# A change to a kernel

A Trainium2 kernel in raw Bass. Each change is traced through the code before it is run; then its result is given, and at the end why.

## The inputs

From the reference program:

~~~python
D_MODEL = 1024
BATCH = 1
SEQ = 256
DEPTH = 2
RET_HEADS = 4
RET_DK = 64
RET_DV = 64
RET_CHUNK = 128
ROPE_BASE = 10000.0
RWKV_HEADS = 6
RWKV_HEAD = 64
RWKV_W = RWKV_HEADS * RWKV_HEAD
DECAY_LORA = 64
AAA_LORA = 64
GATE_LORA = 128
RWKV_GN_EPS = 64e-5
GLA_HEADS = 4
GLA_DK = 48
GLA_DV = 96
GLA_GATE_LORA = 16
GLA_GATE_NORMALIZER = 16.0
GLA_CHUNK = 64
D_MIX = RET_HEADS * RET_DV + RWKV_W + GLA_HEADS * GLA_DV
PEER_HEADS = 8
PEER_NKEYS = 128
PEER_NEXPERTS = PEER_NKEYS * PEER_NKEYS
PEER_QDIM = 256
PEER_QHALF = PEER_QDIM // 2
PEER_TOPK = 16
PEER_BLOCK = 128
NORM_EPS = 1e-6
HEAD_NORM_EPS = 1e-5
RET_SIZES = (RET_HEADS * RET_DK, RET_HEADS * RET_DK, RET_HEADS * RET_DV, RET_HEADS * RET_DV)
RWKV_SIZES = (RWKV_W, RWKV_W, RWKV_W, DECAY_LORA, AAA_LORA, GATE_LORA)
GLA_SIZES = (GLA_HEADS * GLA_DK, GLA_HEADS * GLA_DK, GLA_HEADS * GLA_DV, GLA_GATE_LORA, GLA_HEADS * GLA_DV)
GROUP_SIZES = (sum(RET_SIZES), sum(RWKV_SIZES), sum(GLA_SIZES))
def setup_inputs(seed: int = 0) -> dict:
    key = jax.random.key(seed)
    ks = iter(jax.random.split(key, 32))
    nrm = lambda shape, scale: jax.random.normal(next(ks), shape, jnp.float32) * scale
    L = DEPTH
    return {
        "x": nrm((BATCH, SEQ, D_MODEL), 1.0),
        "norm_mix": 1.0 + nrm((L, D_MODEL), 0.02),
        "norm_ffn": 1.0 + nrm((L, D_MODEL), 0.02),
        "norm_final": 1.0 + nrm((D_MODEL,), 0.02),
        "w_in": nrm((L, D_MODEL, D_IN), D_MODEL ** -0.5),
        "w_out": nrm((L, D_MIX, D_MODEL), D_MIX ** -0.5),
        "rwkv_mu": jax.random.uniform(next(ks), (L, sum(RWKV_SIZES)), jnp.float32),
        "rwkv_w_up": nrm((L, DECAY_LORA, RWKV_W), 0.5 * DECAY_LORA ** -0.5),
        "rwkv_w_bias": jax.random.uniform(next(ks), (L, RWKV_W), jnp.float32, -6.0, 1.0),
        "rwkv_a_up": nrm((L, AAA_LORA, RWKV_W), AAA_LORA ** -0.5),
        "rwkv_a_bias": nrm((L, RWKV_W), 0.5),
        "rwkv_g_up": nrm((L, GATE_LORA, RWKV_W), GATE_LORA ** -0.5),
        "rwkv_k_k": 0.85 + nrm((L, RWKV_W), 0.1),
        "rwkv_k_a": 1.0 + nrm((L, RWKV_W), 0.1),
        "rwkv_r_k": nrm((L, RWKV_HEADS, RWKV_HEAD), 0.1),
        "rwkv_ln_w": 1.0 + nrm((L, RWKV_W), 0.02),
        "rwkv_ln_b": nrm((L, RWKV_W), 0.02),
        "gla_gk_up": nrm((L, GLA_GATE_LORA, GLA_HEADS * GLA_DK), GLA_GATE_LORA ** -0.5),
        "gla_gk_bias": nrm((L, GLA_HEADS * GLA_DK), 0.5),
        "gla_norm_w": 1.0 + nrm((L, GLA_HEADS * GLA_DV), 0.02),
        "peer_w_q": nrm((L, D_MODEL, PEER_HEADS * PEER_QDIM), D_MODEL ** -0.5),
        "peer_sub_keys": nrm((L, PEER_HEADS, 2, PEER_NKEYS, PEER_QHALF), PEER_QHALF ** -0.5),
        "peer_u": nrm((L, PEER_NEXPERTS, D_MODEL), D_MODEL ** -0.5),
        "peer_v": nrm((L, PEER_NEXPERTS, D_MODEL), PEER_TOPK ** -0.5),
    }
def setup_inputs(seed=0):
    import zlib
    import numpy as np
    out = dict(_drawn_inputs(seed))
    spreads = {}
    factors = {'norm_final': 9.046,
     'rwkv_ln_w': 2.903,
     'rwkv_ln_b': 3.049,
     'gla_norm_w': 2.971,
     'norm_ffn': 3.118}
    for name, (base, spread) in spreads.items():
        noise = np.random.default_rng([zlib.crc32(name.encode()), seed]).standard_normal(out[name].shape)
        drawn = base * np.exp(spread * noise) if base else spread * noise
        out[name] = __import__('jax').numpy.asarray(drawn.astype(out[name].dtype))
    for name, factor in factors.items():
        out[name] = (out[name] * factor).astype(out[name].dtype)
    return out
~~~

## The kernel

This version passes the check below. Parts that the changes do not touch are left out, as marked.

~~~python
from contextlib import ExitStack
import numpy as np
import concourse.bass as bass
from concourse import mybir
F32 = mybir.dt.float32
F32R = mybir.dt.float32r
U32 = mybir.dt.uint32
F16 = mybir.dt.float16
I32 = mybir.dt.int32
ALU = mybir.AluOpType
ACT = mybir.ActivationFunctionType
AX = mybir.AxisListType
# ... lines 13 to 30 left out
N_BODY, EXP_BODY, FREE, QB = 32, 7, 9, 10
N_QUAD = S // 4
ONES = 5
LATE = 4 * QB
# ... lines 35 to 62 left out
def trunk(nc, x_in, w_in, w_out, cols, small, rows, norm_final, w_q, keys, u_t, v_t, const, xconst, out):
    with ExitStack() as ctx:
# ... lines 65 to 232 left out
        def freed(n):
            if n in SPLIT:
                return lows_made(SPLIT.index(n), 3)
            return ring_free, n - N_IN + 1
        def group_done(n):
            return w_done, 4 * SPLIT.index(n) + 4
        def u_lows_made(m, j, few):
            if few:
                return (u_lo, 2 * (j - 1) + D_FEW.index(m) + 1) if m in D_FEW else (u_lo_pool, 8 + 6 * (j - 1) + P_MANY.index(m) + 1)
            if m in D_MANY:
                return u_lo, 2 * (FREE - 1) + 6 * (j - FREE) + D_MANY.index(m) + 1
            return u_lo_pool, 8 + 6 * (FREE - 1) + 2 * (j - FREE) + P_FEW.index(m) + 1
        block = ctx.enter_context(nc.Block())
        early = layer_sems[:layer_sems.index(sc_out) + 1]
        @block.sync
        def _(sp):
# ... lines 249 to 259 left out
            for l in range(L):
# ... lines 261 to 285 left out
                for j in range(FREE + 1, N_BODY):
# ... lines 287 to 290 left out
                for i in range(2):
                    sp.wait_ge(*u_lows_made(4 * i + 2, N_BODY - 1, False))
                    sp.wait_ge(*u_lows_made(4 * i + 3, N_BODY - 1, False))
# ... lines 294 to 317 left out
        def _(pe):
# ... lines 319 to 614 left out
            def turn_out(first, last):
                for t in range(NT):
                    for i, c in enumerate(OUT_CHUNKS[first:last]):
                        mm = pe.transpose(PS[:, 2 * t + i // 4, (i % 4) * P:(i % 4 + 1) * P], HN[:, t, c * P:(c + 1) * P], ident)
                    mm.then_inc(ot_done, 1)
            def out_product(i, t, f):
                n = N_IN + i // 2
                pe.wait_ge(ring_landed[n % 2], 16 * (n // 2))
                w = RING[:, n % 2, :].rearrange("p (c n) -> p c n", c=2)
                return pe.matmul(PS[:, 4 + 2 * t + f, :], OT[:, i, t * P:(t + 1) * P], w[:, i % 2, f * 512:(f + 1) * 512],
                                 start=i == 0, stop=i == DC - 1, skip_group_check=True)
            def out_group_used(g):
                pe.wait_ge(res_done, g + 1)
                pe.sem_inc(ring_free, 1)
            def project_out():
                pe.wait_ge(chunk_o_out, 2)
                for i in range(N_EARLY):
                    for t in range(NT if i >= 4 else 1):
                        for f in range(2):
                            mm = out_product(i, t, f)
                    if i in (1, 3):
                        mm.then_inc(res_done, 1)
                        out_group_used(i // 2)
                pe.wait_ge(rwkv_ready, 1)
                turn_out(N_EARLY, DC)
                pe.wait_ge(ot_out, 4)
                for t in range(NT):
                    for f in range(2):
                        mm = out_product(5, t, f)
                mm.then_inc(res_done, 1)
                out_group_used(2)
                for t in range(NT):
                    for f in range(2):
                        out_product(6, t, f)
                        out_product(7, t, f).then_inc(res_done, 1)
                out_group_used(6)
            def queries():
                for g in range(PH):
                    if g >= 4:
                        pe.wait_ge(q_out, g - 3)
                    split_products(N_IN + g, 4 + g % 4, 1 if g == 0 else None)
                pe.wait_ge(keys_landed, 16)
                for t in range(NT):
                    for m in range(4):
                        if t:
                            pe.wait_ge(sc_out, m + 1)
                        pe.wait_ge(q_out, 2 * m + 2 if t == 0 else PH)
                        for i in range(4):
                            b = 4 * m + i
                            mm = pe.matmul(PS[:, m, i * P:(i + 1) * P], QT[:, b, t * P:(t + 1) * P], KEYS[:, b * P:(b + 1) * P],
                                           start=True, stop=True)
                        mm.then_inc(sc_done, 1)
            def turn_sel():
                pe.wait_ge(sel_ready, 1)
                for i, src in enumerate((I1F, I2F, GATE)):
                    for t in range(NT):
                        mm = pe.transpose(PS[:, i, t * P:(t + 1) * P], src[:, t * PH:(t + 1) * PH, :], ident)
                    mm.then_inc(sel_done, 1)
            def u_half(m, j, few):
                e, f = m // 2, m % 2
                first = j is None
                if first:
                    pe.wait_ge(u_lo_pool, m + 1)
                else:
                    pe.wait_ge(*u_lows_made(m, j, few))
                if f == 0:
                    if first and e < 2:
                        pe.wait_ge(q_out, PH)
                    elif first:
                        pe.wait_ge(u_act, e - 1)
                    else:
                        pe.wait_ge(u_act, 4 * j + e - 1)
                w_hi = EH[:, m % 4, :].rearrange("p (c n) -> p c n", c=4)
                w_lo = EL[:, m % 4, :].rearrange("p (c n) -> p c n", c=4)
                o = PS[:, 4 + e % 2, 0:S]
                for c in range(4):
                    d = 4 * f + c
                    pe.matmul(o, w_hi[:, c, :], HTH[:, d, :], start=d == 0, stop=False)
                    pe.matmul(o, w_hi[:, c, :], HTL[:, d, :], start=False, stop=False)
                    mm = pe.matmul(o, w_lo[:, c, :], HTH[:, d, :], start=False, stop=d == DC - 1)
                mm.then_inc(u_done, 1)
            def quad(i, q):
                pe.wait_ge(hot_gate, q + 1)
                pe.wait_ge(quad_out, q + 1)
                for t in range(4):
# ... lines 700 to 711 stand in the diff
                pe.wait_ge(a_lo, 4 * j + e + 1)
                for t in range(NT):
                    o = PS[:, 2 * t + f, :]
                    a_hi_t, a_lo_t = AH[:, e % 2, t * P:(t + 1) * P], AL[:, e % 2, t * P:(t + 1) * P]
                    start = first and e == 0
                    pe.matmul(o, a_hi_t, EH[:, m % 4, :], start=start, stop=False, skip_group_check=True)
                    pe.matmul(o, a_hi_t, EL[:, m % 4, :], start=False, stop=False, skip_group_check=True)
                    mm = pe.matmul(o, a_lo_t, EH[:, m % 4, :], start=False, stop=True, skip_group_check=True)
                mm.then_inc(v_done, 1)
            def v_ending():
                for t in range(NT):
                    for m in range(4, 8):
                        e, f = m // 2, m % 2
                        pe.wait_ge(v_lo, 248 + m + 1)
                        pe.wait_ge(a_lo, 4 * (N_BODY - 1) + e + 1)
                        o = PS[:, 2 * t + f, :]
                        a_hi_t, a_lo_t = AH[:, e % 2, t * P:(t + 1) * P], AL[:, e % 2, t * P:(t + 1) * P]
                        pe.matmul(o, a_hi_t, EH[:, m % 4, :], start=False, stop=False, skip_group_check=True)
                        pe.matmul(o, a_hi_t, EL[:, m % 4, :], start=False, stop=False, skip_group_check=True)
                        mm = pe.matmul(o, a_lo_t, EH[:, m % 4, :], start=False, stop=True, skip_group_check=True)
                        if t == NT - 1:
                            mm.then_inc(v_done, 1)
                        elif m >= 6:
                            mm.then_inc(v_top, 1)
            for l in range(L):
                turn_h(0)
                group(0)
                pe.wait_ge(go, l + 1)
                for g in range(1, 3):
                    group(g)
                lora()
                group(3)
                group(4)
                kk_sums()
                group(5)
                group(6)
                gk_up()
                kk_spread()
                group(7)
                gate_and_bonus()
                group(8)
                v_tok()
                group(9)
                pe.wait_ge(vtok_out, 2)
                level(0, 4)
                group(10, 0)
                pe.wait_ge(gs_out, 1)
                level(1, 4)
                group(10, 1)
                pe.wait_ge(gs_out, 2)
                level(2, 4)
                group(11)
                turn_qk()
                pe.wait_ge(gs_out, 3)
                level(3, 4)
                pe.wait_ge(rot_out, 2)
                scores(0, 6)
                group(12, 0)
                pe.wait_ge(gs_out, 4)
                level(4, 4)
                pe.wait_ge(score_out, 2)
                scores(1, 6)
                group(12, 1)
                pe.wait_ge(gs_out, 5)
                level(5, 4)
                pe.wait_ge(score_out, 4)
                retention_outputs()
                group(13, 0)
                pe.wait_ge(gs_out, 6)
                level(6, 4)
                group(13, 1)
                pe.wait_ge(gs_out, 7)
                level(7, 4)
                group(14, 0)
                pe.wait_ge(gs_out, 8)
                level(8, 4)
                group(14, 1)
                units()
                invert()
                chunks()
                project_out()
                turn_h(1)
                queries()
                for m in range(8):
                    u_half(m, None, True)
                pe.sem_inc(passed, 1)
                with pe.Fori(1, FREE) as j:
                    for m in range(8):
                        u_half(m, j, True)
                for m in range(4):
                    u_half(m, FREE, False)
                turn_sel()
# ... lines 804 to 811 stand in the diff
                    for m in range(8):
                        v_half(m, j, False)
                for m in range(4):
                    v_half(m, N_BODY - 1, False)
                v_ending()
                if l < L - 1:
                    pe.wait_ge(v_done, 256)
                    pe.sem_inc(arrived, 1)
        @block.scalar
        def _(act):
            steps = [0]
            def link(ins):
                steps[0] += 1
                ins.then_inc(act_step, 1)
                act.wait_ge(act_step, steps[0])
            def squares(k, t, f):
                a = 8 * k + 2 * t + f
                act.activation(SQUARES[k][:, t, f * 512:(f + 1) * 512], X[:, t, f * 512:(f + 1) * 512], ACT.Square, accum_out=STAT[:, a:a + 1]).then_inc(sumsq_ready, 1)
            def root(k, t):
                a = 8 * k + 4 + t
                act.wait_ge(rms_ready, NT * k + t + 1)
                act.activation(STAT[:, a:a + 1], STAT[:, a:a + 1], ACT.Sqrt, scale=1.0 / D).then_inc(rstd_ready, 1)
            def root_table():
                act.activation(STAT[:, 62:63], KONST[:, 0:1], ACT.Sqrt)
            def h_split(col, k):
                for c in range(DC):
                    if c % 2 == 0:
                        act.wait_ge(h_turned, 4 * k + c // 2 + 1)
                    act.activation(HTH[:, c, :], PS[:, 4 - 4 * k + c // 2, c % 2 * S:(c % 2 + 1) * S], ACT.Identity, scale=COLS[:, col + c:col + c + 1]).then_inc(h_hi, 1)
            def landed(i):
                n = SPLIT[i]
                if n == 1:
                    act.wait_ge(second_landed, 16 * l + 16)
                else:
                    act.wait_ge(ring_landed[n % 2], 16 * (n // 2))
            def w_high(i, m):
                act.wait_ge(w_done, 4 * i - 3 + m)
                act.copy(EH[:, m, :], RING[:, SPLIT[i] % 2, m * 512:(m + 1) * 512]).then_inc(w_hi, 1)
            def w_split(i):
                landed(i)
                for m in range(4):
                    w_high(i, m)
            def first_split(m):
                act.copy(EH[:, m, :], RING[:, 0, m * 512:(m + 1) * 512]).then_inc(w_hi, 1)
            def w_split_in(g):
                w_split(g)
            def evac_group(g):
                act.wait_ge(*group_done(g))
                ps = PS[:, g % 4, :].rearrange("p (b n) -> p b n", b=2)
                if g < 6:
                    if g == 0:
                        act.wait_ge(zeros_ready, 1)
                    if g >= 2:
                        act.wait_ge(mixed, g - 1)
                    ins = act.copy(RAW[:, g % 2, :, 1:257], ps)
                elif g == 6:
                    ins = act.mul(GQK[:, 0:2, :], ps, float(GDK) ** -0.5)
                elif g == 7:
                    ins = act.copy(GQK[:, 2:4, :], ps)
                elif g < 12:
                    ins = act.copy(ZRET[:, :, (g - 8) * 256:(g - 7) * 256], ps)
                else:
                    ins = act.copy(ZGLA[:, :, (g - 12) * 256:(g - 11) * 256], ps)
                ins.then_inc(proj_out, 1)
            def u_split(m, j, first):
                if m % 4 == 0:
                    act.wait_ge(uring[m // 4], 16 * (j + 1))
                if first and m < 4:
                    act.wait_ge(w_done, 4 * len(SPLIT) - 3 + m)
                else:
                    act.wait_ge(u_done, 8 * j + m - 3)
                act.copy(EH[:, m % 4, :], RING[:, m // 4, (m % 4) * 512:(m % 4 + 1) * 512]).then_inc(u_hi, 1)
            def u_gelu(e, j):
                act.wait_ge(u_done, 8 * j + 2 * e + 2)
                act.activation(ACTS[:, 4 * j + e, :], PS[:, 4 + e % 2, 0:S], ACT.Gelu).then_inc(u_act, 1)
            def u_gelu_late(e, j):
                act.wait_ge(u_done, 8 * j + 2 * e + 2)
                act.wait_ge(u_mul, 4 * (j - QB) + e + 1)
                act.activation(PS[:, 6 + e % 2, 0:S], PS[:, 4 + e % 2, 0:S], ACT.Gelu).then_inc(u_act, 1)
            def u_pair(e, j):
                for m in (2 * e + 4, 2 * e + 5):
                    u_split(m % 8, j + m // 8, False)
            def u_body(j):
                for e in range(4):
                    u_pair(e, j)
                    u_gelu(e, j)
            def ones(at, n):
                act.activation(ACTS[:, at, :], KONST[:, 0:1].unsqueeze(2).broadcast_to([P, n, S]), ACT.Identity, bias=1.0, scale=0.0).then_inc(ones_ready, 1)
            def gate_rows(i, q, first, last):
                if first == 0:
                    act.wait_ge(hot_eq, q + 1)
                for n in range(first, last):
                    gate = (GATET, GATEL)[n // 4][:, bass.ds(4 * q + n % 4, 1)]
                    ins = act.activation(HOT[i][:, 8 + n, :], HOT[i][:, 4 + n % 4, :], ACT.Identity, scale=gate)
                if last == 8:
                    ins.then_inc(hot_gate, 1)
            def u_and_gates(j, quads, last):
                q = 3 * (j - QB)
                def split(m):
                    if m < 8 or not last:
                        u_split(m % 8, j + m // 8, False)
                    else:
                        v_split(m - 8, 0, True)
# ... lines 915 to 942 stand in the diff
                if first and m < 4:
                    act.wait_ge(u_done, 253 + m)
                else:
                    act.wait_ge(v_done, 8 * j + m - 3)
                act.copy(EH[:, m % 4, :], RING[:, m // 4, (m % 4) * 512:(m % 4 + 1) * 512]).then_inc(v_hi, 1)
            def a_split(e, j, first):
                if first and e < 2:
                    if e == 0:
                        act.wait_ge(quad_out, 3 + N_QUAD)
                else:
                    if first and e == 2:
                        act.wait_ge(u_mul, 2 + 128 - LATE)
                    act.wait_ge(v_done, 8 * j + 2 * e - 2)
                act.copy(AH[:, e % 2, :], ACTS[:, 4 * j + e, :]).then_inc(a_hi, 1)
            for t in range(NT):
                act.wait_ge(x_landed[t], 16)
                for f in range(2):
                    squares(0, t, f)
                root(0, t)
            act.wait_ge(first_landed, 32)
            for m in range(4):
                first_split(m)
            for l in range(L):
                steps[0] = 0
                act.wait_ge(first_landed, 32 * l + 32)
                h_split(C_MIX, 0)
                w_split_in(1)
                act.wait_ge(go, l + 1)
                def gates_of_decay():
                    for c in range(CT):
                        o = slice(c % 2 * 256, c % 2 * 256 + 256)
                        act.activation(SIGA[:, c, 0, :], PS[:, 4 + c // 2, o], ACT.Sigmoid, bias=COLS[:, C_WB + c:C_WB + c + 1]).then_inc(sig_ready, 1)
                        act.activation(SIGA[:, c, 1, :], PS[:, 6 + c // 2, o], ACT.Sigmoid, bias=COLS[:, C_AB + c:C_AB + c + 1]).then_inc(sig_ready, 1)
                def decays_of(pairs):
                    for c, k in pairs:
                        n = 16 + 2 * (c * NT + k)
                        act.activation(E1[:, c, k, :], CUM[:, c, k, :], ACT.Exp, scale=LOG_DECAY_SCALE, bias=STAT[:, n:n + 1])
                        act.activation(E2[:, c, k * P:(k + 1) * P], CUM[:, c, k, 1:129], ACT.Exp, scale=-LOG_DECAY_SCALE, bias=STAT[:, n + 1:n + 2])
                all_pairs = [(c, k) for c in range(CT) for k in range(NT)]
                evac_group(0)
                w_split_in(2)
                act.wait_ge(mixed, 1)
                act.activation(FM[:, 1, :], FM[:, 1, :], ACT.Sigmoid).then_inc(sig_ready, 1)
                act.activation(FM[0:64, 0, :], FM[0:64, 0, :], ACT.Tanh).then_inc(tanh_ready, 1)
                evac_group(1)
                w_split_in(3)
                evac_group(2)
                act.wait_ge(lora_done, CT)
                gates_of_decay()
                w_split_in(4)
                evac_group(3)
                act.wait_ge(mixed, 3)
                for c in range(CT):
                    act.activation(BT[:, c, :], FM[:, 2 + c, :], ACT.Identity, scale=COLS[:, C_KK + c:C_KK + c + 1])
                for c in range(CT):
                    ins = act.activation(KKN[:, c, :], FM[:, 2 + c, :], ACT.Square, scale=COLS[:, C_KK + c:C_KK + c + 1])
                ins.then_inc(kksq_ready, 1)
                w_split_in(5)
                evac_group(4)
                w_split_in(6)
                evac_group(5)
                act.wait_ge(kkmax_ready, 1)
                act.activation(HOTX[:, 12:24], HOTX[:, 0:12], ACT.Sqrt).then_inc(kksqrt_ready, 1)
                act.wait_ge(cum_ready, 1)
                decays_of(all_pairs[:3])
                w_split_in(7)
                evac_group(6)
                decays_of(all_pairs[3:])
                act.activation(STAT[:, 28:31], CUM[:, :, 1, 64], ACT.Exp, scale=LOG_DECAY_SCALE).then_inc(exp_ready, 1)
                act.wait_ge(gk_out, 1)
                link(act.activation(GE[:, 0, :, :], GB[:, :, :], ACT.Abs))
                link(act.activation(GE[:, 0, :, :], GE[:, 0, :, :], ACT.Exp, scale=-1.0))
                act.activation(GE[:, 0, :, :], GE[:, 0, :, :], ACT.Ln, bias=1.0).then_inc(gln_ready, 1)
                w_split_in(8)
                evac_group(7)
                for i in range(NT):
                    act.wait_ge(gg_done, i + 1)
                    act.copy(GG[:, i, :], PS[:, 6 + i, 0:390]).then_inc(gg_out, 1)
                w_split_in(9)
                evac_group(8)
# ... lines 1023 to 1153 left out
                for i in range(2):
                    gate_rows(i, i, 0, 8)
                with act.Fori(QB, N_BODY - 2) as j:
                    u_and_gates(j, 3, False)
                u_and_gates(N_BODY - 2, 2, False)
                u_and_gates(N_BODY - 1, 0, True)
# ... lines 1160 to 1188 left out
        def _(dve):
# ... lines 1190 to 1436 left out
            def few_lows(n):
                for _ in range(n):
                    j, m = 1 + few_made[0] // 2, D_FEW[few_made[0] % 2]
                    few_made[0] += 1
                    u_lows(m, j)
# ... lines 1442 to 1487 left out
                        few_lows(1)
                link(ins)
                for u in range(16):
                    ins = dve.max(TOPV[:, u, 8:16], CAND2[:, u, :])
                link(ins)
                for u in range(16):
                    ins = dve.max_index(POS[:, u, 8:16].bitcast(U32), TOPV[:, u, 8:16], CAND2[:, u, :])
                    if u == 3:
                        few_lows(1)
                link(ins)
                link(dve.tensor_tensor(GATE[:, :, :], TOPV[:, :, :], TOPV[:, :, 0:1].broadcast_to([P, 16, 16]), ALU.subtract))
                dve.sem_inc(gdiff_ready, 1)
                at = DECODE[:, 7, :, :]
                dve.tensor_copy(PICK[:, :, :], ROWKEY[:, :, 0:1].broadcast_to([P, 16, 16]))
                link(dve.tensor_copy(at, POS[:, :, :].bitcast(U32)))
                def counted(ins):
                    steps[0] += 1
                    ins.then_inc(dve_step, 1)
                def all_but(n):
                    dve.wait_ge(dve_step, steps[0] - n)
                def overwrite(dst, i, src):
                    counted(dve.copy_predicated(dst[:, :, :], DECODE[:, i % 7, :, :].bitcast(U32), src.broadcast_to([P, 16, 16])))
                for i in range(1, 17):
                    if i < 16:
                        counted(dve.tensor_scalar(DECODE[:, i % 7, :, :], at, float(ROW_AT[i]), None, ALU.is_ge))
                    if i > 1:
                        all_but(1 if i < 16 else 0)
                        overwrite(PICK, i - 1, ROWKEY[:, :, i - 1:i])
                    if i in (1, 8):
                        few_lows(1)
                all_but(0)
                few_lows(1)
                counted(dve.scalar_tensor_tensor(COLN[:, :, :], at, 128.0, PICK[:, :, :], ALU.mult, ALU.subtract))
                counted(dve.tensor_copy(PICKI[:, :, :].bitcast(I32), PICK[:, :, :]))
                all_but(0)
                counted(dve.tensor_copy(at, COLN[:, :, :]))
                counted(dve.tensor_scalar(PICKI[:, :, :].bitcast(I32), PICKI[:, :, :].bitcast(I32), 127, None, ALU.bitwise_and))
                all_but(0)
                counted(dve.tensor_copy(I1F[:, :, :], PICKI[:, :, :].bitcast(I32)))
                for i in range(1, 17):
                    if i < 16:
                        counted(dve.tensor_scalar(DECODE[:, i % 7, :, :], at, 128.0 * (i - 1), None, ALU.is_gt))
                    if i > 1:
                        all_but(1 if i < 16 else 0)
                        overwrite(I2F, i - 1, x[:, :, 1, i - 1:i])
                    if i in (2, 9):
                        few_lows(1)
                all_but(0)
                few_lows(1)
            def gates():
                dve.wait_ge(gexp_ready, 1)
                link(dve.tensor_reduce(STAT[:, 16:32], GATE[:, :, :], AX.X, ALU.add))
                link(dve.reciprocal(STAT[:, 32:48], STAT[:, 16:32]))
                link(dve.tensor_tensor(GATE[:, :, :], GATE[:, :, :], STAT[:, 32:48].unsqueeze(2).broadcast_to([P, 16, 16]), ALU.mult))
                dve.sem_inc(sel_ready, 1)
            def u_lows(m, j):
                dve.wait_ge(u_hi, 8 * j + m + 1)
                dve.tensor_tensor(EL[:, m % 4, :], RING[:, m // 4, (m % 4) * 512:(m % 4 + 1) * 512], EH[:, m % 4, :].bitcast(F32), ALU.subtract).then_inc(u_lo, 1)
            def v_lows(m, j):
                dve.wait_ge(v_hi, 8 * j + m + 1)
                dve.tensor_tensor(EL[:, m % 4, :], RING[:, m // 4, (m % 4) * 512:(m % 4 + 1) * 512], EH[:, m % 4, :].bitcast(F32), ALU.subtract).then_inc(v_lo, 1)
            def a_lows(e, j):
                dve.wait_ge(a_hi, 4 * j + e + 1)
                dve.tensor_tensor(AL[:, e % 2, :], ACTS[:, 4 * j + e, :], AH[:, e % 2, :].bitcast(F32), ALU.subtract).then_inc(a_lo, 1)
            def hots(i, q, first):
                if not first:
                    dve.wait_ge(quad_done, q - 2)
                dve.tensor_tensor(HOT[i][:, 0:8, :], IOTAH.unsqueeze(1).broadcast_to([P, 8, P]),
                                  IDXQ[:, bass.ds(q, 1), :].rearrange("p a m -> p (a m)").unsqueeze(2).broadcast_to([P, 8, P]), ALU.is_equal).then_inc(hot_eq, 1)
            def gated(i, q, multiplied):
                dve.wait_ge(quad_done, q + 1)
                dve.wait_ge(u_mul, 2 + multiplied)
                a = ACTS[:, :, bass.ds(4 * q, 4)]
                dve.scalar_tensor_tensor(a, PS[:, i, :].rearrange("p (t e) -> p e t", t=4), 1.0 / GATE_SCALE, a, ALU.mult, ALU.mult).then_inc(quad_out, 1)
            def u_muls(e, j, quads):
                dve.wait_ge(u_act, 4 * j + e + 1)
                dve.wait_ge(quad_out, 3 + quads)
                a = ACTS[:, bass.ds(4 * j + e, 1), :].rearrange("p a n -> p (a n)")
                dve.tensor_tensor(a, a, PS[:, 6 + e % 2, 0:S], ALU.mult).then_inc(u_mul, 1)
            def u_and_gated(j, quads, next_quads, last):
# ... lines 1568 to 1574 stand in the diff
                def next_lows(m):
                    if not last:
                        u_lows(m, j + 1)
                    else:
                        v_lows(m, 0)
# ... lines 1580 to 1599 stand in the diff
            for t in range(NT):
                scaled_diagonal(0, t)
            w_lows(0)
            dve.wait_ge(rows_made, 2 * TOPK)
            for l in range(L):
                steps[0] = 0
                dve.wait_ge(first_landed, 32 * l + 32)
                h_lows(C_MIX, 0)
                w_lows(1)
                dve.wait_ge(go, l + 1)
                for g in range(4):
                    if g:
                        w_lows(g + 1)
                    mix(g)
                scans()
                w_lows(5)
                mix(4)
                kk_max()
                keys_scaled()
                w_lows(6)
                kk_turned()
                mix(5)
                bonus()
                w_lows(7)
                gla_biases()
                kk_units()
                rows_of_a()
                w_lows(8)
                gla_gates()
                columns_of_b()
                w_lows(9)
                w_lows(10)
                dve.wait_ge(folded, 1)
                dve.wait_ge(gacc_zero, 1)
                level(0, 4)
                rotate(0)
                level(1, 4)
                w_lows(11)
                rotate(1)
                level(2, 4)
                w_lows(12)
                level(3, 4)
                decayed(0, 6)
                level(4, 4)
                decayed(1, 6)
                w_lows(13)
                level(5, 4)
                level(6, 4)
                w_lows(14)
                level(7, 4)
                level(8, 4)
                rwkv_units()
                rwkv_chunks()
                rwkv_out()
                dve.sem_inc(rwkv_ready, 1)
                for t in range(NT):
                    for f in range(2):
                        dve.wait_ge(res_done, 4 + 2 * t + f)
                        xs = X[:, t, f * 512:(f + 1) * 512]
                        dve.tensor_tensor(xs, xs, PS[:, 4 + 2 * t + f, :], ALU.add).then_inc(res_out, 1)
                        if t == 1:
                            w_low(N_IN, f)
                    scaled_diagonal(1, t)
                for m in range(2, 4):
                    w_low(N_IN, m)
                h_lows(C_FFN, 1)
                for i in range(N_IN + 1, len(SPLIT)):
                    w_lows(i)
                topk()
                dve.sem_inc(passed, 1)
                gates()
                few_lows(2 * (FREE - 1) - few_made[0])
                for m in D_MANY:
                    u_lows(m, FREE)
                dve.sem_inc(u_mul, 2)
                dve.sem_inc(quad_out, 3)
                dve.wait_ge(sel_out, 4)
                dve.scalar_tensor_tensor(GATEL[:, :], PS[:, 2, 0:S], GATE_SCALE, GATET[:, :], ALU.mult, ALU.subtract).then_inc(sel_out, 1)
                for i in range(3):
                    hots(i, i, True)
                    u_lows(i, QB)
                dve.wait_ge(ones_ready, EXP_BODY + 4)
                dve.wait_ge(u_act, LATE)
                with dve.Fori(QB, N_BODY - 2) as j:
                    u_and_gated(j, 3, 3, False)
                u_and_gated(N_BODY - 2, 3, 1, False)
                u_and_gated(N_BODY - 1, 1, 0, True)
# ... lines 1687 to 1718 left out
        def _(pool):
            pool.wait_ge(const_landed, 16)
            def u_lows(m, j):
                pool.wait_ge(u_hi, 8 * j + m + 1)
                pool.tensor_tensor(EL[:, m % 4, :], RING[:, m // 4, (m % 4) * 512:(m % 4 + 1) * 512], EH[:, m % 4, :].bitcast(F32), ALU.subtract).then_inc(u_lo_pool, 1)
# ... lines 1724 to 1752 left out
            for l in range(L):
# ... lines 1754 to 1787 left out
                for m in range(8):
                    u_lows(m, 0)
                pool.sem_inc(passed, 1)
                with pool.Fori(1, FREE) as j:
                    for m in P_MANY:
                        u_lows(m, j)
                for m in P_FEW:
                    u_lows(m, FREE)
                pool.wait_ge(sel_ready, 1)
                pool.memset(ACTS[:, STAGE1:128, :], 1.0).then_inc(ones_ready, 1)
                with pool.Fori(QB, N_BODY) as j:
                    for m in P_FEW:
                        u_lows(m, j)
# ... lines 1801 to 1880 left out
~~~

## The check

Each version is built for the chip and then run in the instruction-level simulator with its race detector on. The run must end, and the outputs must be finite and agree with the reference within bounds. A version can fail by a data race, a semaphore race, a deadlock, NaN or inf, wrong values, a read of memory that it has not written, or a refusal by the build. The simulator fills memory that was never written with NaN and refuses most reads of bytes that still belong to an earlier tile. The race detector takes semaphore waits and drains, with what follows from them, as order. Queue order serves between TensorE's matmuls and transposes, except in the row-tile case below; on another engine it does not order a compute instruction's write after an earlier compute instruction's read, whatever the distance. It also counts as data races, when nothing orders them, two engines on one PSUM bank and 32-partition quadrant, reads included; two matmuls from different row tiles of one tiling mode into one bank and quadrant; and two Pool instructions in which different Q7 cores both read or both write the same 16 partitions, the cores being counted from each operand's start partition. A wait on an engine's compute instruction covers its earlier compute instructions. Most reads of SBUF or PSUM bytes last written under another tensor's name are refused, padding included.

## Change 1, to the kernel above

~~~diff
--- before.py
+++ after.py
@@ -700,12 +700,12 @@
                     pe.matmul(PS[:, i, t * P:(t + 1) * P], HOT[i][:, 8 + t, :], HOT[i][:, t, :], start=True, stop=False)
                     mm = pe.matmul(PS[:, i, t * P:(t + 1) * P], HOT[i][:, 12 + t, :], HOT[i][:, t, :], start=False, stop=True)
                 mm.then_inc(quad_done, 1)
-            def u_and_quads(j, after):
+            def u_and_quads(j, quads):
                 for m in range(8):
                     u_half(m, j, False)
-                    if m in after:
-                        i = after.index(m)
-                        quad(i, 3 * (j - QB) + i)
+                    if m == 4:
+                        for i in range(quads):
+                            quad(i, 3 * (j - QB) + i)
             def v_half(m, j, first):
                 e, f = m // 2, m % 2
                 pe.wait_ge(v_lo, 8 * j + m + 1)
@@ -804,8 +804,8 @@
                 for m in range(4, 8):
                     u_half(m, FREE, False)
                 with pe.Fori(QB, N_BODY - 1) as j:
-                    u_and_quads(j, (1, 4, 6))
-                u_and_quads(N_BODY - 1, (1,))
+                    u_and_quads(j, 3)
+                u_and_quads(N_BODY - 1, 1)
                 for m in range(8):
                     v_half(m, 0, True)
                 with pe.Fori(1, N_BODY - 1) as j:
@@ -915,28 +915,31 @@
                         if m % 2 == 0:
                             a_split((m - 8) // 2, 0, True)
                 split(4)
+                if quads:
+                    gate_rows(2, q + 2, 0, 2)
+                u_gelu_late(0, j)
                 split(5)
-                u_gelu_late(0, j)
                 if quads:
-                    gate_rows(2, q + 2, 0, 6)
+                    gate_rows(2, q + 2, 2, 6)
                 split(6)
                 u_gelu_late(1, j)
-                split(7)
                 if quads:
                     gate_rows(2, q + 2, 6, 8)
-                    gate_rows(0, q + 3, 0, 4)
+                split(7)
                 split(8)
+                if quads:
+                    gate_rows(0, q + 3, 0, 8)
                 split(9)
                 u_gelu_late(2, j)
-                if quads:
-                    gate_rows(0, q + 3, 4, 8)
                 if quads == 3:
                     gate_rows(1, q + 4, 0, 2)
                 split(10)
+                if quads == 3:
+                    gate_rows(1, q + 4, 2, 4)
                 u_gelu_late(3, j)
                 split(11)
                 if quads == 3:
-                    gate_rows(1, q + 4, 2, 8)
+                    gate_rows(1, q + 4, 4, 8)
             def v_split(m, j, first):
                 if m % 4 == 0:
                     act.wait_ge(vring[m // 4], 16 * (j + 1))
@@ -1568,7 +1571,7 @@
                 q, done = 3 * (j - QB), 4 * (j - QB)
                 def quad_step(i):
                     if i < quads:
-                        gated(i, q + i, done + i)
+                        gated(i, q + i, done + (2, 3, 3)[i])
                 def hot_step(i):
                     if i < next_quads:
                         hots(i, q + 3 + i, False)
@@ -1580,20 +1583,20 @@
                         if m % 2 == 0:
                             a_lows(m // 2, 0)
                 u_lows(4, j)
+                u_muls(0, j, q)
                 u_lows(5, j)
-                quad_step(0)
+                u_lows(6, j)
+                u_muls(1, j, q)
                 hot_step(0)
-                u_lows(6, j)
-                u_muls(0, j, q + min(1, quads))
-                quad_step(1)
                 next_lows(0)
                 hot_step(1)
-                u_muls(1, j, q + min(2, quads))
+                quad_step(0)
                 next_lows(1)
+                hot_step(2)
+                next_lows(2)
+                u_muls(2, j, q + min(1, quads))
+                quad_step(1)
                 quad_step(2)
-                next_lows(2)
-                hot_step(2)
-                u_muls(2, j, q + quads)
                 if last:
                     v_lows(3, 0)
                 u_muls(3, j, q + quads)
~~~

### Trace

1. Hunks in order.
   - PE `u_and_quads`: all `quad` calls now follow `u_half(4, j)`. They used to follow m = 1, 4 and 6. Touches PS banks 0-2, HOT, `hot_gate`, `quad_out`, `quad_done`.
   - PE call sites: 3 quads for j = 10..30, 1 for j = 31.
   - ACT `u_and_gates`: moves `gate_rows` pieces, gelu 0 and the splits around one another. Touches HOT rows 8-15, PS banks 4-7, EH, `hot_eq`, `hot_gate`, `u_act`, `u_hi`.
   - DVE `quad_step`: the `u_mul` target becomes `2 + done + (2, 3, 3)[i]`.
   - DVE body: `u_muls` 0 and 1 come before any `quad_step`; `quad_step(0)` comes after `next_lows(0)`; `quad_step` 1 and 2 come after `u_muls(2)`. Touches ACTS, EL, AL, HOT, `quad_out`, `u_mul`.

2. Quad counts. With QB = 10 and q = 3(j-10), j = 10..30 gives 21 × 3 = 63 quads, and j = 31 gives one more, q = 63. That is 64 = `N_QUAD` with S = 256. On ACT, two initial gates plus three per trip for j = 10..29 make 62; j = 30 with `quads` = 2 adds q+2 = 62 and q+3 = 63. All 64 are gated before PE needs them, so the counts agree.

3. Do the PE quads meet their waits on the first trip (j = 10, q = 0)? `quad(2, 2)` needs `hot_gate >= 3` and `quad_out >= 3`. The latter holds from `dve.sem_inc(quad_out, 3)`. The third `hot_gate` comes from `gate_rows(2, q + 2, 6, 8)`, placed after gelu 1, which needs `u_done >= 8j+4`, that is `u_half(3)`. PE has passed that half before it reaches the quads. This closes.

4. Do the HOT rows have overwrite hazards? `gate_rows(2, q+2, 0, 2)` waits `hot_eq >= q+3`. The matching `hots(2, q+2)` waited `quad_done >= q`, so quad q-1, the last reader of HOT[2], is finished. `gate_rows(0, q+3, 0, 8)` waits `hot_eq >= q+4`, and that `hots` waited `quad_done >= q+1`. The pieces with `first` above 0 follow the piece that waited on the same ACT queue. No hazard remains.

5. ACTS order between `gated` and `u_muls`, both on DVE, where queue order is not enough. At j = 10, done = 0:
   - `u_muls(0)` and `u_muls(1)` wait `quad_out >= 3 + q`, so every earlier `gated` is complete.
   - `quad_step(0)` waits `u_mul >= 2 + 2`, covering multiplications 0 and 1.
   - `u_muls(2)` waits `quad_out >= 3 + q + 1`, covering `quad_step(0)`.
   - `quad_step(1)` and `(2)` wait `u_mul >= 2 + 3`; they write disjoint token columns `4q..4q+3`.
   - `u_muls(3)` waits `quad_out >= 3 + q + 3`.

   At a middle trip, j = 20, done = 40, and `quad_step(0)` waits `u_mul >= 44`, which also covers `u_muls(3, 19)`. No race.

6. PSUM banks. Gelu 2 rewrites bank 6 after `u_mul >= done + 3`; with the initial 2, that means `u_muls(0, j)` has read it. Gelu 3 does the same on bank 7 at `done + 4`. `u_half(4)` rewrites bank 4 after `u_act >= 4j+1`, once gelu 0 has read it. Each quad bank waits `quad_out` for its earlier `gated`. The Trainium skill's PSUM page makes two engines in one bank and quadrant a collision; every such pair here has a wait.

7. Does a middle trip (j = 20, q = 30, done = 40) run through without a cycle?
   - DVE `u_muls(0)` needs gelu 0, which needs `u_done >= 162`. PE gives that from lows 0 and 1 made in trip 19.
   - `u_lows(5)` and `u_lows(6)` need splits 5 and 6, which need only `u_done` up to 163.
   - `hots(0, 33)` needs `quad_done >= 31`, reached after `u_half(4)`; `u_lows(4)` is already issued.
   - `next_lows(0)` needs split(8): `u_done >= 165`, which `u_half(4)` supplies.
   - ACT `gate_rows(0, 33, ...)` needs `hot_eq >= 34`, from that `hots(0, 33)`.
   - `next_lows(1)` needs split(9): `u_done >= 166`, from `u_half(5)` after the quads.
   - `gate_rows(1, 34, 0, 2)` needs `hots(1, 34)`, placed before `next_lows(1)`.

   The ordinary trip has no cycle, because `next_lows` there calls only `u_lows(m, j + 1)`.

8. The last trip, j = 31, q = 63, `last` true, differs. DVE `next_lows(0)` takes its other branch: `v_lows(m, 0)`, then `if m % 2 == 0: a_lows(m // 2, 0)`. So at m = 0 DVE runs `v_lows(0, 0)`, waiting `v_hi >= 1`, then `a_lows(0, 0)`, which starts with `dve.wait_ge(a_hi, 4 * j + e + 1)`, that is `a_hi >= 1`. Who gives the first `a_hi`?

9. ACT in that trip reaches `split(8)`, which runs `v_split(0, 0, True)` and then `a_split(0, 0, True)`. In `a_split` with `first` true and e = 0 the line is `act.wait_ge(quad_out, 3 + N_QUAD)`, a wait for 67; only after it does `act.copy(AH...)` increment `a_hi`.
   At this point `quad_out` is 3 + 63 = 66, from trips 10..30. The 67th increment belongs to `gated(0, 63, ...)`, issued by `quad_step(0)` in trip 31. The new DVE order is `hot_step(0)`, `next_lows(0)`, `hot_step(1)`, `quad_step(0)`, so that `gated` stands behind `a_lows(0, 0)` on the same queue.

10. Can anything break the cycle? `quad_out` is incremented in the printed code only by the initial 3 and by `gated`; `a_hi` only by `a_split`. DVE halts on `a_hi >= 1` ahead of `gated(0, 63)`; ACT halts on `quad_out >= 67` ahead of the first `a_hi`. The wait is a true dependence too, as `AH` must copy the finished ACTS tile 0. Before the change `quad_step(0)` stood ahead of `next_lows(0)`, so ACT could get 67. Some lines are left out, but none lies inside either queue's stretch here: both bodies are printed. The cycle stands on every schedule of layer 0.

11. Remaining places. On ACT at j = 31 `quads` is 0, so no `gate_rows` runs. PE's `quad(0, 63)` needs `hot_gate >= 64`, met in trip 30, and its `u_half` steps 5 to 7 have their lows. PE then waits in `v_half(0, 0, True)` on `a_lo >= 1`, a consequence of the same stop.

12. Weighing: trips 10 to 30 are ordered and live, with no race found in ACTS, HOT or PSUM. Trip 31 of the first layer holds a certain circular wait between DVE (`a_hi`) and ACT (`quad_out`), met before any output is written. The forecast is a deadlock.

Verdict before the run: it deadlocks (chance of passing: 3 in 100).

### Result

The version deadlocked.

~~~text
DeadlockException: Deadlock detected!
simulate(): machine quiescent with 24 timeline(s) still parked — deadlock:
  core 0 I-10579: parked on SemWait { wait: SyncWait { sync_type: semaphore, id: 231, ant_name: Some("a_hi"), wait_mode: sem_ge_imm, wait_value: Some(1), wait_reg: None }, receive_overhead_ns: 7 }
  core 0 I-12298: parked on SemWait { wait: SyncWait { sync_type: semaphore, id: 104, ant_name: Some("layer_go"), wait_mode: sem_ge_imm, wait_value: Some(2), wait_reg: None }, receive_overhead_ns: 35 }
  core 0 I-12500: parked on SemWait { wait: SyncWait { sync_type: semaphore, id: 230, ant_name: Some("v_lo"), wait_mode: sem_ge_reg, wait_value: None, wait_reg: Some("SP_tmp_412") }, receive_overhead_ns: 0 }
  core 0 I-3761: parked on SemWait { wait: SyncWait { sync_type: semaphore, id: 232, ant_name: Some("a_lo"), wait_mode: sem_ge_imm, wait_value: Some(1), wait_reg: None }, receive_overhead_ns: 29 }
[cut]
~~~

## Trying a fix

Steps 8 to 10 found this fault: the stop on `a_hi` >= 1 is `a_lows(0, 0)` in trip 31, ahead of `gated(0, 63)`, whose increment `a_split(0, 0, True)` awaits as `quad_out` >= 67; `a_lo` >= 1 follows. `quad_step(0)` must precede `next_lows(0)`.

~~~diff
--- before.py
+++ after.py
@@ -1589,7 +1589,7 @@
                 u_muls(1, j, q)
                 hot_step(0)
+                quad_step(0)
                 next_lows(0)
                 hot_step(1)
-                quad_step(0)
                 next_lows(1)
                 hot_step(2)
~~~

`quad_step(0)` needs `quad_done` >= q + 1, which PE gives after `u_half(4)`, and `u_mul` >= `done` + 4, given by the two multiplications above it. In trip 31 `quad_out` reaches 67 before `a_lows(0, 0)`. `a_lows(1, 0)` then needs only `u_half(6)` and gelu 2, both free of `u_muls(2)`. Low order, counts and ACTS waits stay. The remaining risk is a hidden race in the regrouped quads or gates, which looks small. Chance of passing: 91 in 100.

The patched version passed the check.

The run confirms that the circular wait is gone; the patched version was not run on a chip. The patch cures the fault but orders more than needed: "`quad_step(0)` must precede `next_lows(0)`" holds for trip 31 alone, yet trips 10 to 30 lose the change's later place too.

## Why change 1 failed

The rule comes from the code: an increment that another engine awaits cannot stand on its own queue behind a wait which that engine answers only after it has received the increment. Before the change, `quad_step(0)` stood ahead of `next_lows(0)` in every trip, the last included. A chip would hang too: the Trainium skill's PSUM page calls the ScalarE and VectorE queues strict FIFO, and its page on hangs lists unsatisfiable semaphore waits as a cause.

The trace in hindsight. Step 9 decided it, prepared by step 8, and step 10 rightly found no other source for the missing increment. The printed waits on `a_hi` and `a_lo` agree with them and with step 11's remark on PE; the line for ACT's wait on `quad_out` is not among those printed and follows from the code. Recounts hold: 63 + 1 = 64 quads, `u_done >= 165` for `split(8)` at j = 20, and `u_mul >= 44` for `quad_step(0)` there. The patched version keeps the regrouped quads, gates and multiplications of steps 3 to 6 and passes with them. It does not test step 7's exact order on DVE, since `quad_step(0)` now stands earlier in trips 10 to 30 as well. No second fault showed.

To carry over. When work is moved later in a loop body shared with a peeled last trip, trace that trip's `last` branch by itself: check that no wait now stands ahead, on the same queue, of the increment that the other engine needs to answer it.
